# A change to a kernel

A Trainium2 kernel in raw Bass. Each change is traced through the code before it is run; then its result is given, and at the end why.

## The inputs

From the reference program:

~~~python
D_MODEL = 1024
BATCH = 1
SEQ = 512
DEPTH = 2
DEC_BATCH = 1
DEC_SEQ = 64
PAST_LEN = 512
CHUNK = 64
N_META = 16
Q_BLOCK = 128
N_EVEN = (DEPTH + 1) // 2
N_ODD = DEPTH // 2
HG_HEADS = 4
HG_DK = 128
HG_DV = 128
HG_QK = HG_HEADS * HG_DK
HG_VO = HG_HEADS * HG_DV
FOX_HEADS = 4
FOX_DH = 128
FOX_W = FOX_HEADS * FOX_DH
FOX_FORGET_INIT = 2.0
EVEN_IN = 2 * HG_QK + 2 * HG_VO + 3 * FOX_W + FOX_HEADS
EVEN_OUT = HG_VO + FOX_W
MLA_HEADS = 8
MLA_Q_LORA = 512
MLA_KV_LORA = 256
MLA_NOPE = 128
MLA_ROPE = 64
MLA_V = 128
ODD_IN = MLA_Q_LORA + MLA_KV_LORA + MLA_ROPE
ROPE_BASE = 10000.0
N_EXPERTS = 16
N_GROUPS = 4
EXPERTS_PER_GROUP = N_EXPERTS // N_GROUPS
TOP_K = 2
D_EXPERT = 256
ALPHA = (2 * DEPTH) ** 0.25
BETA = (8 * DEPTH) ** -0.25
LN_EPS = 1e-5
RMS_EPS = 1e-6
kernel_name = 'hybrid_streaming_encoder_step'
~~~

The reference program's inputs, by name, type and shape:

~~~text
x_prompt: float32 [1, 512, 1024]
x_sample: float32 [1, 64, 1024]
state_hgrn2: float32 [1, 1, 4, 128, 128]
cache_fox_k: float32 [1, 1, 512, 4, 128]
cache_fox_v: float32 [1, 1, 512, 4, 128]
cache_fox_logf: float32 [1, 1, 512, 4]
cache_mla_ckv: float32 [1, 1, 512, 256]
cache_mla_kpe: float32 [1, 1, 512, 64]
meta_tokens: float32 [16, 1024]
even_w_in: float32 [1, 1024, 3588]
hg_lb_logits: float32 [3, 512]
hg_norm_g: float32 [1, 4, 128]
fox_forget_bias: float32 [1, 4]
even_w_out: float32 [1, 1024, 1024]
mla_w_in: float32 [1, 1024, 832]
mla_q_norm_g: float32 [1, 512]
mla_kv_norm_g: float32 [1, 256]
mla_w_uq: float32 [1, 512, 1536]
mla_w_uk: float32 [1, 256, 8, 128]
mla_w_uv: float32 [1, 256, 8, 128]
mla_w_out: float32 [1, 1024, 1024]
ln_mix_g: float32 [2, 1024]
ln_mix_b: float32 [2, 1024]
ln_ffn_g: float32 [2, 1024]
ln_ffn_b: float32 [2, 1024]
router_w: float32 [1024, 16]
router_bias: float32 [16]
moe_w_gate: float32 [2, 16, 1024, 256]
moe_w_up: float32 [2, 16, 1024, 256]
moe_w_down: float32 [2, 16, 256, 1024]
~~~

## The kernel

This version passes the check below. Parts that the changes do not touch are left out, as marked.

~~~python
from contextlib import ExitStack
import numpy as np
import concourse.bass as bass
from concourse import mybir
F32 = mybir.dt.float32
BF16 = mybir.dt.bfloat16
I32 = mybir.dt.int32
ALU = mybir.AluOpType
ACT = mybir.ActivationFunctionType
AX = mybir.AxisListType.X
D = 1024
KD = D // 128
SEQ, NS, NM, PAST = 512, 64, 16, 512
TILES = [128, 128, 128, 128, NS + NM]
NT = len(TILES)
TOK = sum(TILES)
# ... lines 17 to 21 left out
NE, DE = 16, 256
ALPHA = 4.0 ** 0.25
LN_EPS, RMS_EPS = 1e-5, 1e-6
# ... lines 25 to 27 left out
SLOT = 2048
CAPS = [96, 96, 128, 96] * 4
BASE = [sum(CAPS[:e]) for e in range(NE)]
NX = sum(CAPS) // 128
NOV = 12
NSLOTS = (NX + NOV) * 128
BLOCKS = [[next(e for e in range(NE) if BASE[e] <= 128 * x + 32 * j < BASE[e] + CAPS[e]) for j in range(4)]
          for x in range(NX)]
LAST = [max(x for x in range(NX) if e in BLOCKS[x]) for e in range(NE)]
# ... lines 37 to 94 left out
    def __init__(self, sem, keys, step=1):
        self.sem = sem
# ... lines 97 to 102 left out
        self.eng, self.sem, self.n = eng, sem, 0
# ... lines 104 to 113 left out
def build_step(nc, const_where, consts, a, o):
    (y_prompt, y_sample, hg_prompt, fk_prompt, fv_prompt, flf_prompt, ckv_prompt, kpe_prompt,
     hg_sample, fk_sample, fv_sample, flf_sample, ckv_sample, kpe_sample) = o
    x_rows = [nc.dram_tensor(f"x_rows{s}", [TOK, D], F32).ap() for s in range(3)]
# ... lines 118 to 121 left out
    with ctx:
        def sb(name, shape, dt=F32):
            return ctx.enter_context(nc.sbuf_tensor(name, shape, dt))
        def sem(name):
            return ctx.enter_context(nc.semaphore(name))
        def signal(name, keys, step=1):
            return Signal(sem(name), keys, step)
# ... lines 129 to 137 left out
        ident, reset = const("ident"), const("reset")
# ... lines 139 to 144 left out
        ring = sb("ring", [128, 6 * SLOT])
        xr = sb("xr", [128, 2, D])
        rb = sb("rb", [128, 2, D])
        lng = sb("lng", [128, 2, D])
# ... lines 149 to 151 left out
        ARENA = 23808
        arena = sb("arena", [128, ARENA])
        cursor = [0]
        def col(n):
            c = cursor[0]
            cursor[0] += n
            assert cursor[0] <= 704
            return small[:, c:c + n]
        psum = [ctx.enter_context(nc.psum_tensor(f"pair{p}", [128, 1024], F32)) for p in range(4)]
# ... lines 161 to 233 left out
        yb = r4.take(2 * D).rearrange("p (b n) -> p b n", b=2)
        eg = r4.take(2 * 256).rearrange("p (b n) -> p b n", b=2)
        hb = r4.take(2 * 256).rearrange("p (b n) -> p b n", b=2)
        hT = r4.take(2 * 256).rearrange("p (b n) -> p b n", b=2)
# ... lines 238 to 248 stand in the diff
        one, neg_half = col(1), col(2)
        ebl = col(12).rearrange("p (b c) -> p b c", b=2)
        hstat = col(4)
        fb4 = vecs[:, 28:29]
        amax, nmax, rsum, rinv = col(3), col(3), col(3), col(3)
# ... lines 254 to 259 stand in the diff
        w_ff = vecs[:, 32 + KD * 32:].rearrange("p (k n) -> p k n", k=KD)
        lg = col(NT * NE).rearrange("p (i e) -> p i e", i=NT)
        sc_ = col(NT * NE).rearrange("p (i e) -> p i e", i=NT)
        mk = col(NT * NE).rearrange("p (i e) -> p i e", i=NT)
        sel1 = col(NT * NE).rearrange("p (i e) -> p i e", i=NT)
# ... lines 265 to 267 left out
        wts = col(2 * NT).rearrange("p (c i) -> p c i", c=2)
# ... lines 269 to 281 left out
        pair_of = {}
        alt = [0]
        def ticket(key, pair=None):
            if pair is None:
                pair = alt[0] % 2
                alt[0] += 1
            order[pair].append(key)
            pair_of[key] = pair
# ... lines 290 to 325 left out
        def plan_out(l):
            for i in range(NT):
                ticket(("wo", l, i))
                ticket(("T", 2 * l, i), 2)
            for g in range(2):
                ticket(("lp", l, g), 3)
                ticket(("lg", l, g), 3)
            ticket(("rk", l), 0)
# ... lines 334 to 341 stand in the diff
            if i + 1 < NT:
                ticket(("T", 1, i + 1), 2)
            ticket(("mi", i), 1 - i % 2)
            if i >= 1:
                ticket(("mt", i - 1), 2)
# ... lines 347 to 369 left out
        class Pairs:
            def __init__(self, what):
                self.of = [signal(f"pair{p}_{what}", order[p]) for p in range(4)]
            def sem(self, key):
                return self.of[pair_of[key]].sem
            def __getitem__(self, key):
                return self.of[pair_of[key]][key]
        pe_full = Pairs("full")
        ps_free = Pairs("free")
        before = {}
# ... lines 380 to 382 left out
        def claim(pe, key):
            if key in before:
                pe.wait_ge(*ps_free[before[key]])
            return psum[pair_of[key]]
        def filled(eng, key):
            eng.wait_ge(*pe_full[key])
            return psum[pair_of[key]]
# ... lines 390 to 452 left out
        sc_sb = signal("probs_scaled", list(range(N_ATT)))
        pz_sb = signal("prompt_probs_padded", [0, 1])
        vz_sb = signal("last_value_rows_zeroed", ["fox", "mla"])
        pez_sb = signal("rope_keys_padded", ["all"])
# ... lines 457 to 472 stand in the diff
        r_e = signal("router_exp_written", [0, 1])
        mk_sb = signal("expert_mask_written", [0, 1])
# ... lines 475 to 481 stand in the diff
        mi_st = [signal(f"mla_stored{b}", [(i, c) for i in range(b, NT, 2)
                                           for c in range(4 if i == 4 else 2)], 16) for b in range(2)]
        pt_sb = Written(lambda j: ("pt", j))
        qp_sb = signal("q_rope_written", list(range(NT)))
# ... lines 486 to 491 left out
        ALLX = [(l, x) for l in range(2) for x in range(NX)]
# ... lines 493 to 498 left out
        gu_ps = signal("gate_up_in_psum", ALLX)
        eg_sb = signal("gate_exp_ready", ALLX)
        h_sb = signal("hidden_written", ALLX)
        hT_ps = signal("hidden_transposed", ALLX)
        hT_sb = signal("hiddenT_written", ALLX)
# ... lines 504 to 510 stand in the diff
                                              "h", "ht", "hs", "dn", "y", "st", "turn")} for l in range(2)]
# ... lines 512 to 522 left out
        for name, slot, last in (("v", 2, ("v", 4)), ("f", 0, ("f", 3)), ("q", 4, ("q", 3)),
                                 ("g", 2, ("g", 4)), ("fq", 2, ("fq", 3)), ("fk", 0, ("fk", 4)),
                                 ("fv", 4, ("fv", 4))):
# ... lines 526 to 565 left out
        def mixed(k, i):
            src = mixT[:, k, :] if k < 4 else xT[:, k, :]
# ... lines 568 to 591 left out
        def _(sp):
            def load_item(n):
                name, slot, _, src, _, view = items[n]
# ... lines 595 to 614 left out
            for l in range(2):
# ... lines 616 to 631 left out
                sp.wait_ge(*pe_full[("lp", l, 1)])
                load_gate_up(l, 4)
                freed = [[e for e in range(NB, NE) if LAST[BEFORE[e]] == x] for x in range(NX)]
                for x in range(NX + 1):
# ... lines 636 to 639 left out
                    if x >= 1:
                        d = x - 1
                        sp.wait_ge(*dn_ps[(l, d)])
# ... lines 643 to 646 left out
                        sp.dma_start(y_rows[l][128 * d:128 * d + 128, :], yb[:, d % 2, :]).then_inc(y_st[d % 2].sem, 16)
# ... lines 648 to 655 left out
                with sp.Fori(0, NOV) as b:
                    with sp.If(count > b):
                        sp.wait_ge(*dn_ps[(l, NX - 1)])
# ... lines 659 to 662 left out
                        le = ex + l * NE
# ... lines 664 to 668 left out
                        sp.dma_start(y_rows[l][bass.ds(b * 128 + NX * 128, 128), :], yb[:, 0, :]
                                     ).then_inc(mk["st"], 16)
                        sp.wait_ge(mk["st"], b * 16 + 16)
                        sp.sem_inc(mk["turn"], 1)
                if l == 0:
                    sp.wait_ge(*cb_sb[(3, "first")])
# ... lines 675 to 680 stand in the diff
        def _(pool):
            zrow = xr[:, 1, :]
# ... lines 683 to 685 left out
            def inverse_root(dst, src, eps, done):
                P, n = src.shape
                chain(pool.tensor_scalar(src, src, eps, None, ALU.add))
                pool.tensor_tensor(dst, src, neg_half[0:P, 0:n], ALU.pow).then_inc(done.sem, 1)
# ... lines 690 to 695 left out
            for u, (h, i) in enumerate(units):
# ... lines 697 to 699 left out
                if u >= 2:
                    pool.wait_ge(*pe_full[("A", u - 2)])
                for n, L in enumerate(LEVELS):
                    both, mid = pairs(bn[:, h % 2, 0, 128 * i:128 * i + 128], L)
                    dst = gbuf[:, u % 2, n, :].rearrange("p (q s r) -> p q s r", s=2, r=L)
# ... lines 705 to 708 left out
                if u == 4:
                    for n in range(NOV):
                        pool.dma_start(y_all[128 * (NX + n):128 * (NX + n) + 128, :], zrow).then_inc(zero_st.sem, 16)
# ... lines 712 to 729 left out
            def store_rows(i, tile, prompt, sample, sm):
                for (lo, hi), dst in row_dst(i, prompt, sample):
                    pool.dma_start(dst, tile[lo:hi, :]).then_inc(sm, 16)
# ... lines 733 to 743 left out
            pool.dma_start(fp[:, 0:NM], lf[0:4, PAST + META0:PAST + TOK], allow_slow_non_contiguous=True).then_inc(lf_st.sem, 16)
            pool.dma_start(flf_sample[0, 0].rearrange("t h -> h t"), lf[0:4, PAST + SEQ:PAST + META0],
# ... lines 746 to 753 stand in the diff
                    pool.wait_ge(*r_mv[(s, i - 2)])
                elif s > 0:
                    pool.wait_ge(*r_mv[(s - 1, i if s == 2 else 4 - b)])
                if s == 0 and i < 4:
                    pool.dma_start(dst, xf[0][128 * i:128 * i + 128, :]).then_inc(sm, 16)
                elif s == 0:
                    pool.dma_start(dst[0:NS], xf[1][:, :]).then_inc(sm, 16)
                    pool.dma_start(dst[NS:NS + NM], xf[2][:, :]).then_inc(sm, 16)
                else:
                    pool.wait_ge(*x_st[b][(s - 1, i)])
                    pool.dma_start(dst[0:TILES[i]], x_rows[s - 1][128 * i:128 * i + TILES[i], :]).then_inc(sm, 16)
            def load_ln_params(s):
                gn, bnm = (("ln_mix_g", "ln_mix_b"), ("ln_ffn_g", "ln_ffn_b"))[s % 2]
                if s > 0:
                    pool.wait_ge(*r_sb[(s - 1, 4)])
                pool.dma_start(lng[:, 0, :], a[gn][s // 2].partition_broadcast(128)).then_inc(lng_in.sem, 16)
                pool.dma_start(lng[:, 1, :], a[bnm][s // 2].partition_broadcast(128)).then_inc(lng_in.sem, 16)
            def scale_row(s, i):
# ... lines 772 to 789 stand in the diff
                scale_row(s, i)
                store_row(s, i)
            def layer_norm_rows(s):
                if s % 2 == 0:
                    load_ln_params(s)
                    load_residual(s, 0)
# ... lines 796 to 803 stand in the diff
                    pool.indirect_dma_start(
                        yg[0:P, i, c, :], None, y_rows[l],
                        bass.IndirectOffsetOnAxis(ap=posi[0:P, c, i:i + 1], axis=0)).then_inc(yg_in[i].sem, 16)
            def experts(l):
                for b in range(2):
                    last = (2 * l, 4 if b == 0 else 3)
                    pool.wait_ge(*x_st[b][last])
                for e in range(NX):
# ... lines 812 to 815 left out
                        pool.wait_ge(*xgT_ps[(l, e - 2)])
                    pool.indirect_dma_start(
# ... lines 818 to 824 stand in the diff
                count = pool.value_load(ovi[0:1, 0:1], min_val=0, max_val=NOV)
                with pool.Fori(0, NOV) as b:
                    with pool.If(count > b):
                        pool.wait_ge(m["id"], b + 1)
                        pool.sem_inc(m["turn"], 1)
                        pool.indirect_dma_start(xg[:, 0, :], None, x_rows[2 * l],
                                                bass.IndirectOffsetOnAxis(ap=ovi[:, 2:3], axis=0)
                                                ).then_inc(m["xg"], 16)
                        pool.wait_ge(m["xg"], b * 16 + 16)
                        pool.wait_ge(m["st"], b * 16 + 16)
# ... lines 835 to 841 stand in the diff
            layer_norm_rows(0)
            experts(0)
# ... lines 844 to 848 left out
            for i in range(NT):
# ... lines 850 to 859 left out
                pool.wait_ge(*mi_ms[i])
# ... lines 861 to 865 left out
                pool.wait_ge(mi_st[b].sem, mi_st[b].total)
            pool.wait_ge(*pe_full[("qt", 4)])
# ... lines 868 to 874 stand in the diff
                P = TILES[i]
                ps = claim(pe, ("T", s, i))
                for k in range(KD):
                    last = pe.transpose(ps[:, 128 * k:128 * k + P], src[0:P, 128 * k:128 * k + 128], ident[0:P, 0:P])
                last.then_inc(pe_full.sem(("T", s, i)), 1)
            def to_tokens(key, i, w, n, chunks=KD, src=None, sl=None):
# ... lines 881 to 885 left out
                last.then_inc(pe_full.sem(key), 1)
            def to_features(key, w, src, ncol):
# ... lines 888 to 894 left out
                last.then_inc(pe_full.sem(key), 1)
# ... lines 896 to 904 left out
            last.then_inc(pe_full.sem(("f", 0)), 1)
# ... lines 906 to 1024 left out
            def att_scores(n):
# ... lines 1026 to 1038 left out
                done = 0
# ... lines 1040 to 1055 left out
                last.then_inc(pe_full.sem(("S", n)), 1)
            def att_transpose(n):
# ... lines 1058 to 1061 left out
                src, eye, R = probs_of(n), ident[0:P, 0:P], own_rows(i)
# ... lines 1063 to 1067 left out
            def att_values(n):
# ... lines 1069 to 1073 left out
                R = own_rows(i)
# ... lines 1075 to 1099 left out
            def out_and_experts(l):
# ... lines 1101 to 1104 left out
                for i in range(NT):
# ... lines 1106 to 1111 left out
                    last.then_inc(pe_full.sem(("wo", l, i)), 1)
# ... lines 1113 to 1128 left out
                last.then_inc(pe_full.sem(("rk", l)), 1)
# ... lines 1130 to 1135 left out
            def slot_tokens(l, g):
                ps = claim(pe, ("ix", l, g))
                for e in IX_GROUPS[g]:
                    pe.wait_ge(*oh_sb[(l, e)])
                    for i in range(NT):
# ... lines 1141 to 1157 stand in the diff
            def router_logits(l, g):
                tiles, lo, hi = ((range(4), 0, 512), (range(4, 5), 512, TOK))[g]
                pe.wait_ge(*evac[("T", 2 * l, tiles[-1])])
                partial_sums(("lp", l, g), rw, lo, hi)
                ps = claim(pe, ("lg", l, g))
# ... lines 1163 to 1165 left out
                last.then_inc(pe_full.sem(("lg", l, g)), 1)
# ... lines 1167 to 1212 left out
            def experts(l):
# ... lines 1214 to 1226 left out
                pe.wait_ge(*y_sa[(l, NX - 1)])
                pe.wait_ge(*y_sd[(l, NX - 1)])
                pe.wait_ge(*ix_sb[(l, LAST_IX)])
                count = pe.value_load(ovi[0:1, 0:1], min_val=0, max_val=NOV)
                with pe.Fori(0, NOV) as b:
                    with pe.If(count > b):
# ... lines 1233 to 1249 left out
                        for k in range(2):
                            last = pe.transpose(psum[3][:, 128 * k:128 * k + 128], hb[:, 0, 128 * k:128 * k + 128], ident)
                        last.then_inc(m["ht"], 1)
                        pe.wait_ge(m["hs"], b + 1)
                        for half in range(2):
                            for k in range(2):
# ... lines 1256 to 1261 stand in the diff
                P = TILES[i]
                pe.wait_ge(*mi_sb[i])
                ps = claim(pe, ("mt", i))
                for k in range(4):
                    pe.transpose(ps[:, 128 * k:128 * k + P], cqb[0:P, i % 2, 128 * k:128 * k + 128], ident[0:P, 0:P])
                for k in range(2):
                    pe.transpose(ps[:, 512 + 128 * k:512 + 128 * k + P], cvb[0:P, i % 2, 128 * k:128 * k + 128], ident[0:P, 0:P])
                pe.transpose(ps[:, 768:768 + P], kpb[0:P, i % 2, :], ident[0:P, 0:P]).then_inc(pe_full.sem(("mt", i)), 1)
            pe.wait_ge(*r_sb[(1, 0)])
            transpose_tile(1, 0, rb[:, 0, :])
            for i in range(NT):
# ... lines 1273 to 1275 left out
                for w, lo, n in ((wq, 0, 512), (wkv, 512, 320)):
# ... lines 1277 to 1279 left out
                    if lo == 0 and i + 1 < NT:
                        pe.wait_ge(*r_sb[(1, i + 1)])
                        transpose_tile(1, i + 1, rb[:, (i + 1) % 2, :])
                last.then_inc(pe_full.sem(("mi", i)), 1)
# ... lines 1284 to 1286 left out
            for j in range(4):
# ... lines 1288 to 1290 left out
                last.then_inc(pe_full.sem(("pt", j)), 1)
            pe.wait_ge(*state_in["q_rope"])
            def rope_t(i):
# ... lines 1294 to 1298 left out
                last.then_inc(pe_full.sem(("qt", i)), 1)
            for i in range(NT):
# ... lines 1301 to 1309 left out
                last.then_inc(pe_full.sem(("qp", i)), 1)
# ... lines 1311 to 1314 left out
            for g in range(2):
# ... lines 1316 to 1322 left out
                for j in range(9):
                    ps = claim(pe, ("mv", g, j))
                    P = TILES[j] if j < 5 else 128
                    src = ckT[:, :, 128 * j:128 * j + P] if j < 5 else ckpT[:, :, 128 * (j - 5):128 * (j - 5) + 128]
# ... lines 1327 to 1329 left out
                    last.then_inc(pe_full.sem(("mv", g, j)), 1)
                pe.wait_ge(*qt_sb[4])
                pe.wait_ge(*mvs_sb[(g, 8)])
                pe.wait_ge(*qn_sb[(g, 3)])
                pe.wait_ge(*kn_sb[(g, 3)])
# ... lines 1335 to 1342 stand in the diff
            copy = act.copy
            act.dma_start(head0["f"], w_in_d["f0"]).then_inc(f0_in.sem, 16)
# ... lines 1345 to 1351 left out
            def q_copy(h):
                if h >= 2:
                    last = ("A", 5 * (h - 2) + 4)
                    act.wait_ge(*pe_full[last])
                copy(token_halves(qk[:, h % 2, 1, 0:TOK]), token_halves(filled(act, ("q", h)))).then_inc(ps_free.sem(("q", h)), 1)
            def f_exp(h):
                if h >= 1:
                    act.wait_ge(*b_sb[h - 1])
                act.activation(token_halves(ft[:, 0, 0:TOK]), token_halves(filled(act, ("f", h))), ACT.Exp, scale=-1.0).then_inc(ps_free.sem(("f", h)), 1)
# ... lines 1361 to 1363 left out
            def b_steps(h):
                b = h % 2
                act.wait_ge(*b_sb[h])
                act.mul(bn[:, b, 0, :], bn[:, b, 1, :], -1.0).then_inc(nb_sb.sem, 1)
# ... lines 1368 to 1380 left out
            def unit_b(u):
# ... lines 1382 to 1390 left out
                st = hstat[0:P, 2 * b:2 * b + 1]
# ... lines 1392 to 1397 left out
            def copy_scaled(dst, key, n, scale):
                ps = filled(act, key)
                src = ps[:, 0:n] if n <= 512 else token_halves(ps)
# ... lines 1401 to 1458 left out
            def att_exp(n):
# ... lines 1460 to 1463 left out
                dst = probs_of(n)[0:P, k0:W]
# ... lines 1465 to 1468 left out
                if kind == "fox":
                    act.activation(dst, dst, ACT.Exp, bias=nmax[0:P, b:b + 1],
                                              accum_out=rsum[0:P, b:b + 1]).then_inc(ex_fox.sem, 1)
                else:
                    act.wait_ge(*pe_full[("PT", n - 3)])
                    start, _ = score_parts(i)
                    src = psum[pair_of[("S", n)]][0:P, start:start + W - k0]
                    filled(act, ("S", n))
                    act.activation(dst, src, ACT.Exp, bias=nmax[0:P, b:b + 1],
                                              accum_out=rsum[0:P, b:b + 1]).then_inc(ps_free.sem(("S", n)), 1)
# ... lines 1479 to 1492 left out
            def out_and_experts(l):
                for i in range(NT):
                    evac_tile(2 * l, i)
                    if i >= 3:
                        lo, hi = ((0, 512), (512, TOK))[i - 3]
                        key = ("lp", l, i - 3)
                        copy(lpart[:, lo:hi], filled(act, key)[:, 0:hi - lo]).then_inc(ps_free.sem(key), 1)
                act.wait_ge(*lg_sb[(l, 1)])
                act.activation(sc_, lg, ACT.Exp, scale=-1.0).then_inc(r_e.sem, 1)
                def rows_copy(e):
# ... lines 1503 to 1505 left out
                    copy(xgT[:, e % 2, 0:4, :], psum[0][:, 0:512].rearrange("p (k n) -> p k n", k=4)).then_inc(xgT_sa.sem, 1)
                rows_copy(0)
                for e in range(NX + 1):
                    if e < NX:
# ... lines 1510 to 1512 left out
                        lo = 512 * (e % 2)
# ... lines 1514 to 1519 stand in the diff
                            act.wait_ge(*y_st[(e - 1) % 2][(l, e - 3)])
                        copy(yb[:, (e - 1) % 2, 0:512], psum[2][:, 0:512]).then_inc(y_sa.sem, 1)
# ... lines 1522 to 1524 left out
                with act.Fori(0, NOV) as b:
# ... lines 1526 to 1537 stand in the diff
                ps = filled(act, ("mt", j))
                cs = slice(128 * j, 128 * j + P)
# ... lines 1540 to 1543 left out
                for v in range(2):
                    half = slice(64 * v, 64 * v + 64)
# ... lines 1546 to 1550 left out
            for i in range(NT):
                if i + 1 < NT:
                    evac_tile(1, i + 1)
                if i < NT:
# ... lines 1555 to 1558 left out
                    if i >= 1:
                        act.wait_ge(*mi_ms[i - 1])
                    act.activation(squares[0:P, 0:QL], ps[0:P, 0:QL], ACT.Square, scale=QL ** -0.5, accum_out=mst[0:P, b, 0:1])
                    act.activation(squares[0:P, QL:QL + KVL], ps[0:P, QL:QL + KVL], ACT.Square, scale=KVL ** -0.5,
                                   accum_out=mst[0:P, b, 1:2]).then_inc(mi_ms.sem, 1)
# ... lines 1564 to 1571 left out
            def rope_copy(j):
                P, key = TILES[j], ("qt", j)
                act.mul(qpT[:, :, 128 * j:128 * j + P],
                             filled(act, key)[:, 0:512].rearrange("p (k t) -> p k t", k=4)[:, :, 0:P], SC_MLA).then_inc(ps_free.sem(key), 1)
# ... lines 1576 to 1580 left out
            for g in range(2):
# ... lines 1582 to 1591 left out
                if g == 0:
                    for b in range(2):
                        act.wait_ge(mi_st[b].sem, mi_st[b].total)
                    act.wait_ge(*pe_full[("qt", 4)])
                for j in range(9):
                    P, key = (TILES[j] if j < 5 else 128), ("mv", g, j)
                    if j == 4:
                        act.wait_ge(*vz_sb["mla"])
# ... lines 1600 to 1605 stand in the diff
            tt, ts, stt, copy = dve.tensor_tensor, dve.tensor_scalar, dve.scalar_tensor_tensor, dve.tensor_copy
            def bc(v, n):
                return v.unsqueeze(len(v.shape)).to_broadcast(list(v.shape) + [n])
# ... lines 1609 to 1614 left out
            tt(tl, tl, mx4.unsqueeze(1).to_broadcast([128, 3, 4]), ALU.subtract).then_inc(lb_done.sem, 1)
# ... lines 1616 to 1626 left out
            def f_steps(h):
# ... lines 1628 to 1633 left out
                if h >= 2:
                    last = ("A", 5 * (h - 2) + 4)
                    dve.wait_ge(*pe_full[last])
                chain(tt(qk[:, b, 0, 0:TOK], f2, f1, ALU.mult))
                ts(f0, f1, omlb[:, h:h + 1], lb[:, h:h + 1], ALU.mult, ALU.add).then_inc(f_sig.sem, 1)
# ... lines 1639 to 1729 left out
            def att_max(n):
# ... lines 1731 to 1735 left out
                src = filled(dve, key)[0:P, start:start + W - k0]
# ... lines 1737 to 1745 left out
                else:
                    dve.tensor_reduce(nmax[0:P, b:b + 1], src, AX, ALU.max, negate=True).then_inc(mx_sb.sem, 1)
            def att_scale(n):
                nb, P, k0 = att_rows(att_units[n][2])
                b, rows = n % 3, probs_of(n)[0:P, k0:80 + 128 * nb]
                dve.wait_ge(*ex_sb[n])
                chain(dve.reciprocal(rinv[0:P, b:b + 1], rsum[0:P, b:b + 1]))
                ts(rows, rows, rinv[0:P, b:b + 1], None, ALU.mult).then_inc(sc_sb.sem, 1)
            def att_own(n):
# ... lines 1755 to 1758 left out
                R = own_rows(att_units[n][2])
                copy(pT[0:R, n % 2, 512:512 + P], ps[0:R, 0:P]).then_inc(pT_b.sem, 1)
            def att_out(n):
# ... lines 1762 to 1764 left out
                dst = mixed((4 if kind == "fox" else 0) + h, i)
                copy(dst, psum[pair_of[("PT", n)]][:, 256:256 + P]).then_inc(ps_free.sem(("PT", n)), 1)
# ... lines 1767 to 1784 left out
            def layer_norm_tile(s, i):
                l, P, b = s // 2, TILES[i], i % 2
                r, src = rb[0:P, b, :], rb[0:P, b, :]
                if (s, i) > (0, 1):
                    ps_, pi = (s, i - 2) if i >= 2 else (s - 1, 4 if b == 0 else 3)
# ... lines 1790 to 1815 stand in the diff
            f80 = lambda v: v.rearrange("p i e -> p (i e)")
            over_i = lambda v: v.unsqueeze(1).to_broadcast([128, NT, v.shape[1]])
            def router(l):
                n20 = lambda v: v.rearrange("p i (g j) -> p (i g) j", j=4)
                S = [f80(r)[:, 0:20] for r in R]
# ... lines 1821 to 1864 left out
            def slots_and_weights(l):
                for c, sel in ((0, sel1), (1, R[4])):
                    chain(tt(R[3], sel, sc_, ALU.mult))
                    chain(dve.tensor_reduce(wts[:, c, :], R[3], AX, ALU.add))
                chain(tt(t5a, wts[:, 0, :], wts[:, 1, :], ALU.add))
# ... lines 1870 to 1877 stand in the diff
                    chain(stt(ovn, cnt, m, ovn, ALU.is_gt, ALU.add))
                chain(dve.tensor_tensor_scan(ovend, const("ones")[:, 0:NE], ovn, 0.0, ALU.mult, ALU.add))
                copy(ovi[:, 0:1], ovend[:, NE - 1:NE])
                chain(tt(cnt, ovend, ovn, ALU.subtract))
                chain(ts(cnt, cnt, 128.0, float(NX * 128), ALU.mult, ALU.add))
# ... lines 1883 to 1900 left out
            def slot_tokens(l, g):
# ... lines 1902 to 1905 left out
                stt(slotf[:, es], ps[:, es, 0], 128.0, slotf[:, es], ALU.mult, ALU.add).then_inc(ps_free.sem(key), 1)
                dve.wait_ge(*ps_free[key])
                copy(sloti[:, es], slotf[:, es]).then_inc(ix_sb.sem, 1)
            def experts(l):
                def rows_copy(e):
# ... lines 1911 to 1913 left out
                    copy(xgT[:, e % 2, 4:8, :], psum[0][:, 512:1024].rearrange("p (k n) -> p k n", k=4)).then_inc(xgT_sd.sem, 1)
# ... lines 1915 to 1993 left out
            def logits_copy(l, g):
                key = ("lg", l, g)
                P, lo, hi = ((128, 0, 4), (TILES[4], 4, 5))[g]
                src = filled(dve, key)[0:P, 512:512 + NT * NE].rearrange("p (i e) -> p i e", i=NT)
# ... lines 1998 to 2024 left out
            def combine_tile(i):
                P = TILES[i]
                acc, second = yg[0:P, i, 0, :], yg[0:P, i, 1, :]
# ... lines 2028 to 2032 left out
            def combined_stats(i):
                P, b = TILES[i], i % 2
                acc, st = yg[0:P, i, 0, :], lst[0:P, b, :]
# ... lines 2036 to 2045 left out
            def combined_norm(i):
# ... lines 2047 to 2050 left out
                dve.wait_ge(*cb_sb[(i, "centred")])
                dve.wait_ge(*r_rs[(1, i)])
                stt(rb[0:P, b, :], yg[0:P, i, 0, :], lrs[0:P, b, 1:2], lng[0:P, 1, :],
                    ALU.mult, ALU.add).then_inc(r_sb.sem, 1)
# ... lines 2055 to 2059 left out
            dve.wait_ge(*r_sb[(1, 0)])
# ... lines 2061 to 2073 left out
            for i in range(NT):
# ... lines 2075 to 2080 left out
                if i >= 2:
                    dve.wait_ge(*pe_full[("qt", i - 2)])
# ... lines 2083 to 2088 left out
                tt(out[:, :, 0, :], v(0), v(1), ALU.subtract)
                tt(out[:, :, 1, :], v(2), v(3), ALU.add).then_inc(qp_sb.sem, 1)
            dve.wait_ge(*qp_sb[NT - 1])
            pad_probs()
# ... lines 2093 to 2100 stand in the diff
        'ln_mix_b', 'ln_ffn_g', 'ln_ffn_b', 'moe_w_gate_up', 'moe_w_down']
_L = NM + SEQ
_OUTS = [(1, SEQ, D), (1, NS, D), (1, 1, HH, DH, DH), (1, 1, _L, FH, DH), (1, 1, _L, FH, DH), (1, 1, _L, FH),
         (1, 1, _L, KVL), (1, 1, _L, ROPE), (1, 1, HH, DH, DH), (1, 1, NS, FH, DH), (1, 1, NS, FH, DH),
         (1, 1, NS, FH), (1, 1, NS, KVL), (1, 1, NS, ROPE)]
def kernel(**inputs):
# ... lines 2107 to 2112 left out
    rows = lambda w: np.asarray(w).reshape(-1, 128, w.shape[-1]).transpose(1, 0, 2)
# ... lines 2114 to 2144 left out
~~~

## The check

Each version is built for the chip and then run in the instruction-level simulator with its race detector on. The run must end, and the outputs must be finite and agree with the reference within bounds. A version can fail by a data race, a semaphore race, a deadlock, NaN or inf, wrong values, a read of memory that it has not written, or a refusal by the build. The simulator fills memory that was never written with NaN and refuses most reads of bytes that still belong to an earlier tile.

## Change 1, to the kernel above

~~~diff
--- before.py
+++ after.py
@@ -238,11 +238,13 @@
         oneh = r4.take(2 * 5 * 64).bitcast(BF16).rearrange("p (b i t) -> p b i t", b=2, i=NT)
         yg = Region(yg_at).take(2 * NT * D).rearrange("p (i c n) -> p i c n", i=NT, c=2)
         wdiag = ring[:, 0:2 * NT * 128].rearrange("p (i c t) -> p i c t", i=NT, c=2)
-        adiag = ring[:, 2 * NT * 128:2 * NT * 128 + 128]
+        x_last = ring[:, 2 * NT * 128:2 * NT * 128 + D]
         x_far = [arena[:, lo:lo + D] for lo in (0, 3552)]
         assert 3552 + D <= yg_at
         qng = r4.take(QL + KVL)
         def residual(s, i):
+            if s == 3 and i == 4:
+                return x_last
             return x_far[i - 2] if s % 2 == 1 and i in (2, 3) else xr[:, i % 2, :]
         lb, omlb, tl = col(4), col(4), vecs[:, 0:12].rearrange("p (j c) -> p j c", j=3)
         mx4, se4 = col(4), col(4)
@@ -254,6 +256,9 @@
         lst = col(24).rearrange("p (b c) -> p b c", b=2)
         lmv = col(4).rearrange("p (b c) -> p b c", b=2)
         lrs = col(4).rearrange("p (b c) -> p b c", b=2)
+        fmv = col(2 * NT).rearrange("p (i c) -> p i c", c=2)
+        frs, fnm = col(NT), col(NT)
+        FINAL = [4, 0, 1, 2, 3]
         mst = col(8).rearrange("p (b c) -> p b c", b=2)
         rbias = vecs[:, 12:28]
         rw = vecs[:, 32:32 + KD * 32].rearrange("p (k n) -> p k n", k=KD)
@@ -334,8 +339,8 @@
             for g in range(len(IX_GROUPS)):
                 ticket(("ix", l, g), 3)
             if l == 1:
-                for i in range(NT):
-                    ticket(("cb", l, i))
+                for i, pair in enumerate((0, 1, 3, 2)):
+                    ticket(("cb", l, i), pair)
         plan_out(0)
         ticket(("T", 1, 0), 2)
         for i in range(NT):
@@ -457,16 +462,16 @@
         pT_a = signal("pT_blocks_written", list(range(N_ATT)))
         pT_b = signal("pT_own_written", list(range(N_ATT)))
         oT_ps = signal("oT_in_psum", list(range(N_ATT)))
-        lnk = [(s, i) for s in range(4) for i in range(NT)]
+        lnk = [(s, i) for s in range(3) for i in range(NT)] + [(3, i) for i in FINAL]
         xr_in = [signal(f"residual_loaded{i}", [(s, i, c) for s in range(4)
                                                 for c in range(2 if (s == 0 and i == 4) else 1)], 16)
                  for i in range(NT)]
         wd_sb = signal("weight_diagonals_written", [1])
         cb_sb = signal("token_rows_combined", [(i, w) for i in range(NT) for w in ("first", "both", "centred")])
-        r_mv = signal("ln_stats_ready", lnk)
+        r_mv = signal("ln_stats_ready", lnk[:3 * NT] + [(3, 4), (3, 3)])
         r_rs = signal("ln_scale_ready", lnk)
         r_sb = signal("ln_written", lnk)
-        x_st = [signal(f"rows_stored{b}", [(s, i) for s in range(4) for i in range(b, NT, 2)], 16)
+        x_st = [signal(f"rows_stored{b}", [(s, i) for s in range(3) for i in range(b, NT, 2)], 16)
                 for b in range(2)]
         lng_in = signal("ln_params_loaded", list(range(4)), 32)
         lg_sb = Written(lambda k: ("lg", *k))
@@ -475,7 +480,7 @@
         rt_sb = signal("router_done", [0, 1])
         oh_sb = signal("onehots_written", [(l, x) for l in range(2) for x in range(NX)])
         ix_sb = signal("slot_tokens_written", [(l, g) for l in range(2) for g in range(len(IX_GROUPS))])
-        mi_ms = signal("mla_mean_squares_ready", list(range(NT)))
+        mi_ms = signal("mla_mean_squares_then_final_stats_ready", list(range(NT)) + [("final", i) for i in range(3)])
         mi_a = signal("mla_rms_ready", list(range(NT)))
         mi_sb = signal("mla_latents_written", list(range(NT)))
         mt_sb = Written(lambda i: ("mt", i))
@@ -504,7 +509,8 @@
         dn_ps = signal("down_in_psum", ALLX)
         y_sa = signal("expert_out_written_act", ALLX)
         y_sd = signal("expert_out_written_dve", ALLX)
-        y_st = [signal(f"expert_out_stored{b}", [le for le in ALLX if le[1] % 2 == b], 16) for b in range(2)]
+        y_st = [signal(f"expert_out_stored{b}", [le for le in ALLX if le[1] % 2 == b]
+                       + ([("final", i) for i in FINAL] if b == 0 else []), 16) for b in range(2)]
         yg_in = [signal(f"token_rows_gathered{i}", [0, 1], 32) for i in range(NT)]
         c_dve, c_act, c_pool = sem("dve_steps"), sem("act_steps"), sem("pool_steps")
         ov = [{k: sem(f"ov_{k}{l}") for k in ("cnt", "oh", "ix", "id", "xg", "tx", "xt", "w", "gu", "ex",
@@ -675,6 +681,11 @@
                     sp.dma_start(uqr, uq_d[:, :, 0:MH * ROPE]).then_inc(state_in.sem, 16)
                     for n in range(n_items0 + 4, len(items)):
                         load_item(n)
+            for i in FINAL:
+                sp.wait_ge(*r_sb[(3, i)])
+                rows = yg[:, i, 0, :]
+                dst = y_prompt[0, 128 * i:128 * i + 128, :] if i < 4 else y_sample[0]
+                sp.dma_start(dst, rows if i < 4 else rows[0:NS, :]).then_inc(y_st[0].sem, 16)
             for s in (st_hg, fv_st, lf_st, fk_st, *mi_st, *x_st, *y_st):
                 sp.wait_ge(s.sem, s.total)
         @block.gpsimd
@@ -746,8 +757,10 @@
                            allow_slow_non_contiguous=True).then_inc(lf_st.sem, 16)
             def load_residual(s, i):
                 b, dst, sm = i % 2, residual(s, i), xr_in[i].sem
-                if s % 2 == 1 and i == 4:
-                    pool.wait_ge(*(pe_full[("cb", 1, 0)] if s == 3 else cb_sb[(0, "first")]))
+                if s == 3 and i == 4:
+                    pool.wait_ge(*dn_ps[(1, LAST[12])])
+                elif s == 1 and i == 4:
+                    pool.wait_ge(*cb_sb[(0, "first")])
                 elif s % 2 == 1 and i >= 2:
                     pool.wait_ge(*dn_ps[(s // 2, LAST[10])])
                 elif i >= 2:
@@ -772,18 +785,13 @@
                 P, b = TILES[i], i % 2
                 pool.wait_ge(*r_mv[(s, i)])
                 inverse_root(lrs[0:P, b, 1:2], lmv[0:P, b, 1:2], LN_EPS / ALPHA ** 2 if s == 1 else LN_EPS, r_rs)
-                if i + 3 < NT and s % 2 == 1:
-                    gather_rows(s // 2, i + 3)
+                if i + 3 < NT and s == 1:
+                    gather_rows(0, i + 3)
             def store_row(s, i):
                 P = TILES[i]
                 pool.wait_ge(*r_sb[(s, i)])
                 t = rb[:, i % 2, :]
-                if s < 3:
-                    pool.dma_start(x_rows[s][128 * i:128 * i + P, :], t[0:P, :]).then_inc(x_st[i % 2].sem, 16)
-                elif i < 4:
-                    pool.dma_start(y_prompt[0, 128 * i:128 * i + 128, :], t).then_inc(x_st[i % 2].sem, 16)
-                else:
-                    pool.dma_start(y_sample[0], t[0:NS, :]).then_inc(x_st[i % 2].sem, 16)
+                pool.dma_start(x_rows[s][128 * i:128 * i + P, :], t[0:P, :]).then_inc(x_st[i % 2].sem, 16)
                 if i + 2 < NT and s % 2 == 0:
                     load_residual(s, i + 2)
             def layer_norm_row(s, i):
@@ -796,8 +804,6 @@
                     load_residual(s, 1)
                 for i in range(NT):
                     layer_norm_row(s, i)
-                    if s == 3 and i == 0:
-                        load_residual(s, 4)
             def gather_rows(l, i):
                 P = TILES[i]
                 for c in range(2):
@@ -818,7 +824,7 @@
                         xg[:, e % 2, :], None, x_rows[2 * l],
                         bass.IndirectOffsetOnAxis(ap=sloti[:, e:e + 1], axis=0)).then_inc(xg_in[e % 2].sem, 16)
                 load_ln_params(2 * l + 1)
-                for i in range(4):
+                for i in range(4 + l):
                     load_residual(2 * l + 1, i)
                 m = ov[l]
                 pool.wait_ge(*xgT_ps[(l, NX - 1)])
@@ -835,7 +841,7 @@
                 pool.wait_ge(*zero_st["all"])
                 for x in (NX - 2, NX - 1):
                     pool.wait_ge(*y_st[x % 2][(l, x)])
-                for i in range(3):
+                for i in (range(3) if l == 0 else FINAL[:4]):
                     gather_rows(l, i)
             pool.wait_ge(*zero_st["all"])
             pool.wait_ge(*g_sb[4])
@@ -868,7 +874,14 @@
             pool.memset(mv_[64:128, 4, :], 0.0).then_inc(vz_sb.sem, 1)
             layer_norm_rows(2)
             experts(1)
-            layer_norm_rows(3)
+            def final_scale(i):
+                P = TILES[i]
+                pool.wait_ge(*(r_mv[(3, i)] if i >= 3 else mi_ms[("final", i)]))
+                inverse_root(frs[0:P, i:i + 1], fmv[0:P, i, 1:2], LN_EPS / ALPHA ** 2, r_rs)
+            final_scale(4)
+            gather_rows(1, 3)
+            for i in range(4):
+                final_scale(i)
         @block.tensor
         def _(pe):
             def transpose_tile(s, i, src):
@@ -1141,17 +1154,18 @@
                         last = pe.matmul(ps[:, 512 + 2 * e:514 + 2 * e], oneh[:, e % 2, i, :], tok2[:, i, :],
                                          start=(i == 0), stop=(i == NT - 1))
                 last.then_inc(pe_full.sem(("ix", l, g)), 1)
-            def combine(l, i):
-                P, s = TILES[i], 2 * l + 1
-                ps = claim(pe, ("cb", l, i))
-                pe.wait_ge(*wd_sb[l])
-                pe.wait_ge(*xr_in[i][(s, i, 0)])
-                pe.wait_ge(*yg_in[i][l])
+            def residual_rows(i):
+                ps = claim(pe, ("cb", 1, i))
+                pe.wait_ge(*xr_in[i][(3, i, 0)])
                 for half in (slice(0, 512), slice(512, 1024)):
-                    pe.matmul(ps[0:P, half], adiag[0:P, 0:P], residual(s, i)[0:P, half], start=True, stop=False)
-                    pe.matmul(ps[0:P, half], wdiag[0:P, i, 0, 0:P], yg[0:P, i, 0, half], start=False, stop=False)
-                    last = pe.matmul(ps[0:P, half], wdiag[0:P, i, 1, 0:P], yg[0:P, i, 1, half], start=False, stop=True)
-                last.then_inc(pe_full.sem(("cb", l, i)), 1)
+                    pe.matmul(ps[:, half], ident, residual(3, i)[:, half], start=True, stop=False)
+            def expert_rows(i):
+                ps = psum[pair_of[("cb", 1, i)]]
+                pe.wait_ge(*yg_in[i][1])
+                for half in (slice(0, 512), slice(512, 1024)):
+                    for c in range(2):
+                        last = pe.matmul(ps[:, half], wdiag[:, i, c, :], yg[:, i, c, half], start=False, stop=(c == 1))
+                last.then_inc(pe_full.sem(("cb", 1, i)), 1)
             def normed_tile(l, i):
                 pe.wait_ge(*r_sb[(2 * l, i)])
                 transpose_tile(2 * l, i, rb[:, i % 2, :])
@@ -1256,6 +1270,7 @@
                                 last = pe.matmul(psum[2][:, 512 * half:512 * half + 512], hT[:, 0, 128 * k:128 * k + 128],
                                                  dn[:, k, 512 * half:512 * half + 512], start=(k == 0), stop=(k == 1))
                         last.then_inc(m["dn"], 1)
+                        pe.wait_ge(m["y"], b + 1)
             out_and_experts(0)
             wq, wkv = weights(pe, "mi0"), weights(pe, "mi1")
             def latents_t(i):
@@ -1335,8 +1350,11 @@
                 pe.wait_ge(*knp_sb[(g, 3)])
                 attention(20 + 20 * g, 40 + 20 * g)
             out_and_experts(1)
-            for i in range(NT):
-                combine(1, i)
+            for i in range(4):
+                residual_rows(i)
+            pe.wait_ge(*wd_sb[1])
+            for i in range(4):
+                expert_rows(i)
         @block.scalar
         def _(act):
             chain = Chain(act, c_act)
@@ -1514,6 +1532,11 @@
                         act.activation(eg[:, e % 2, :], psum[1][:, lo:lo + 256], ACT.Exp, scale=-1.0).then_inc(eg_sb.sem, 1)
                     if e + 1 < NX:
                         rows_copy(e + 1)
+                    if e == NX and l == 1:
+                        for i in range(4):
+                            for c in range(2):
+                                last = act.mul(wdiag[:, i, c, :], ident, wts[:, c, i:i + 1])
+                        last.then_inc(wd_sb.sem, 1)
                     if e >= 1:
                         act.wait_ge(*dn_ps[(l, e - 1)])
                         if e >= 3:
@@ -1526,12 +1549,6 @@
                     with act.If(count > b):
                         act.wait_ge(m["gu"], b + 1)
                         act.activation(eg[:, 0, :], psum[1][:, 0:256], ACT.Exp, scale=-1.0).then_inc(m["ex"], 1)
-                if l == 1:
-                    act.mul(adiag, ident, ALPHA)
-                    for i in range(NT):
-                        for c in range(2):
-                            last = act.mul(wdiag[:, i, c, :], ident, wts[:, c, i:i + 1])
-                    last.then_inc(wd_sb.sem, 1)
             out_and_experts(0)
             def latents_copy(j):
                 P = TILES[j]
@@ -1600,6 +1617,14 @@
                     copy(mv_[0:P, j, :], filled(act, key)[0:P, 0:512]).then_inc(ps_free.sem(key), 1)
                 attention(20 + 20 * g, 40 + 20 * g)
             out_and_experts(1)
+            for i in range(3):
+                ps, scratch = filled(act, ("cb", 1, i))[:, :], arena[:, D + D * (i % 2):2 * D + D * (i % 2)]
+                if i == 2:
+                    act.wait_ge(*mi_ms[("final", 0)])
+                chain(act.activation(scratch, ps, ACT.Identity, scale=1.0 / D, accum_out=fmv[:, i, 0:1]))
+                chain(act.mul(fnm[:, i:i + 1], fmv[:, i, 0:1], -(D ** -0.5)))
+                act.activation(scratch, ps, ACT.Square, scale=D ** -0.5, bias=fnm[:, i:i + 1],
+                               accum_out=fmv[:, i, 1:2]).then_inc(mi_ms.sem, 1)
         @block.vector
         def _(dve):
             chain = Chain(dve, c_dve)
@@ -1790,26 +1815,17 @@
                     dve.wait_ge(*x_st[b][(ps_, pi)])
                     if ps_ < 3:
                         dve.wait_ge(*pe_full[("T", ps_, pi)])
-                if s % 2 == 0:
-                    key = ("wo", l, i)
-                    dve.wait_ge(*xr_in[i][(s, i, 1 if (s == 0 and i == 4) else 0)])
-                    stt(r, xr[0:P, b, :], ALPHA, filled(dve, key)[0:P, :], ALU.mult, ALU.add).then_inc(ps_free.sem(key), 1)
-                    dve.wait_ge(*ps_free[key])
-                else:
-                    key = ("cb", l, i)
-                    src = filled(dve, key)[0:P, :]
+                key = ("wo", l, i)
+                dve.wait_ge(*xr_in[i][(s, i, 1 if (s == 0 and i == 4) else 0)])
+                stt(r, xr[0:P, b, :], ALPHA, filled(dve, key)[0:P, :], ALU.mult, ALU.add).then_inc(ps_free.sem(key), 1)
+                dve.wait_ge(*ps_free[key])
                 st = lst[0:P, b, :]
                 dve.bn_stats(st[:, 0:6], src[:, 0:512])
                 chain(dve.bn_stats(st[:, 6:12], src[:, 512:1024]))
                 dve.bn_aggr(lmv[0:P, b, :], st).then_inc(r_mv.sem, 1)
                 dve.wait_ge(*lng_in[s])
                 dve.wait_ge(*r_mv[(s, i)])
-                centred = stt(r, src, lmv[0:P, b, 0:1], lng[0:P, 0, :], ALU.subtract, ALU.mult)
-                if s % 2 == 1:
-                    centred.then_inc(ps_free.sem(key), 1)
-                    dve.wait_ge(*ps_free[key])
-                else:
-                    chain(centred)
+                chain(stt(r, src, lmv[0:P, b, 0:1], lng[0:P, 0, :], ALU.subtract, ALU.mult))
                 dve.wait_ge(*r_rs[(s, i)])
                 stt(r, r, lrs[0:P, b, 1:2], lng[0:P, 1, :], ALU.mult, ALU.add).then_inc(r_sb.sem, 1)
             R = [rtile(n) for n in range(10)]
@@ -1870,8 +1886,7 @@
                 chain(ts(t5a, t5a, 1e-37, None, ALU.max))
                 chain(dve.reciprocal(t5a, t5a))
                 chain(tt(wts, wts, t5a.unsqueeze(1).to_broadcast([128, 2, NT]), ALU.mult))
-                if l == 0:
-                    chain(ts(wts, wts, 1.0 / ALPHA, None, ALU.mult))
+                chain(ts(wts, wts, 1.0 / ALPHA, None, ALU.mult))
                 chain(tt(cnt, cnt, const("caps"), ALU.subtract))
                 chain(ts(ovn, cnt, 0.0, None, ALU.is_gt))
                 for m in (128.0, 256.0, 384.0):
@@ -2093,8 +2108,38 @@
             attention(20, 40)
             attention(40, 60)
             out_and_experts(1)
-            for i in range(NT):
-                layer_norm_tile(3, i)
+            def final_stats(i, src):
+                P = TILES[i]
+                st = lst[0:P, i % 2, :]
+                dve.bn_stats(st[:, 0:6], src[:, 0:512])
+                chain(dve.bn_stats(st[:, 6:12], src[:, 512:1024]))
+                dve.bn_aggr(fmv[0:P, i, :], st).then_inc(r_mv.sem, 1)
+            def final_norm(i, src, stats, done):
+                P = TILES[i]
+                rows = yg[0:P, i, 0, :]
+                dve.wait_ge(*stats)
+                centred = stt(rows, src, fmv[0:P, i, 0:1], lng[0:P, 0, :], ALU.subtract, ALU.mult)
+                if done is None:
+                    chain(centred)
+                else:
+                    centred.then_inc(ps_free.sem(done), 1)
+                    dve.wait_ge(*ps_free[done])
+                dve.wait_ge(*r_rs[(3, i)])
+                stt(rows, rows, frs[0:P, i:i + 1], lng[0:P, 1, :], ALU.mult, ALU.add).then_inc(r_sb.sem, 1)
+            P = TILES[4]
+            acc, second = yg[0:P, 4, 0, :], yg[0:P, 4, 1, :]
+            dve.wait_ge(*lng_in[3])
+            dve.wait_ge(*xr_in[4][(3, 4, 0)])
+            dve.wait_ge(*yg_in[4][1])
+            chain(stt(acc, acc, wts[0:P, 0, 4:5], x_last[0:P, :], ALU.mult, ALU.add))
+            chain(stt(acc, second, wts[0:P, 1, 4:5], acc, ALU.mult, ALU.add))
+            final_stats(4, acc)
+            final_norm(4, acc, r_mv[(3, 4)], None)
+            for i in range(4):
+                ps = filled(dve, ("cb", 1, i))[:, :]
+                if i == 3:
+                    final_stats(i, ps)
+                final_norm(i, ps, r_mv[(3, 3)] if i == 3 else mi_ms[("final", i)], ("cb", 1, i))
 _INS = ['x_prompt', 'x_sample', 'x_t', 'vectors', 'state_hgrn2', 'cache_fox_k', 'cache_fox_v', 'cache_fox_logf', 'cache_mla_ckv',
         'cache_mla_kpe', 'meta_tokens', 'even_w_in', 'hg_norm_g', 'even_w_out',
         'mla_w_in', 'mla_q_norm_g', 'mla_kv_norm_g', 'mla_w_uq', 'mla_w_uk', 'mla_w_uv', 'mla_w_out', 'ln_mix_g',
~~~

### Trace

1. Hunks, in order.
- `adiag` is replaced by `x_last` = ring[1280:2304]. `residual(3,4)` returns it.
- New columns: `fmv` (10), `frs` (5), `fnm` (5), and `FINAL = [4,0,1,2,3]`.
- Tickets `cb` cover four tiles on pairs 0, 1, 3, 2.
- `lnk`, `r_mv`, `x_st`, `mi_ms` and `y_st[0]` get new key lists.
- SP stores the final rows out of `yg`.
- Pool: tile 4's residual is loaded early, gathers run 4, 0, 1, 2 and then 3, and `final_scale` is new.
- PE: `combine` is split into `residual_rows` and `expert_rows`, and a wait on `m["y"]` is added in the overflow loop.
- ACT: `wdiag` is written at e == NX, before the overflow loop; final statistics are added for tiles 0 to 2.
- DVE: the odd branch leaves `layer_norm_tile`, `wts` is scaled by 1/ALPHA in both layers, and the final norms are new.

2. Arithmetic. Before, LN ran on ALPHA·x + y with eps. Now it runs on x + y/ALPHA, from `ident` and `wts` scaled by 1/ALPHA, with eps `LN_EPS / ALPHA ** 2`. The two are equal. On ACT, Identity with scale 1/D accumulates the mean. `fnm` = −mean·D^-0.5, and Square of x·D^-0.5 + fnm accumulates the variance. Values agree.

3. Does any signal count disagree with its increments?
- `r_mv`: 15 keys, then (3,4), (3,3). DVE calls `final_stats(4, ...)` and then `final_stats(3, ...)`, in that order.
- `r_rs`: Pool scales 4, 0, 1, 2, 3, as in `lnk`. `r_sb`: DVE norms run in the same order.
- `mi_ms`: five keys plus three, all from ACT, i = 0, 1, 2.
- `x_st` stops at s = 2, and `store_row` no longer has an s = 3 store.
- `y_st[0]` gains five stores of 16. Pool's earlier wait for (1,12) precedes gather 4, which precedes `r_sb[(3,4)]`, so no final store can fill that count. The five share a semaphore in flight, but only the total is waited on afterwards, which is sound for DMAs finishing out of order.

4. `x_last` bytes. CAPS sum to 1664, so NX = 13. Expert 12 covers 1248 to 1343, so LAST[12] = 10. `load_residual(3, 4)` waits `dn_ps[(1, 10)]` and then `x_st[0][(2,4)]` before reading x_rows[2]. The columns cross the 2048 boundary into slot 1. The ring's other two-slot items ("f" 0, "g" 2, "q" 4) suggest an expert's gate-up fills slots 0 and 1. The line mapping expert 12 to slot 0 is left out, so this rests on the consistent wait.

5. `wdiag` = ring[0:1280] is now written at e == 13. Just before, at e = 12, ACT ran `act.wait_ge(*dn_ps[(l, e - 1)])`, i.e. dn_ps 11, later than the dn_ps 10 that frees expert 12's bytes. Is `wts` ready? The gathers feeding block 11 follow `ix_sb`, incremented by DVE in `slot_tokens`, while `wts` is finished by chained steps in `slots_and_weights`; where the two functions are called is not shown. The earlier ACT read of `wts` also stood after experts. Could the overflow weight load overwrite `wdiag` or `x_last`? SP's destination (lines 659 to 668) is left out. This stays an open risk; no printed line shows a collision.

6. PSUM reuse. Tile i uses psum 0, 1, 3, 2, and `residual_rows(3)` writes psum[2]. In overflow, DVE reads psum[2] for the result after `m["dn"]`. Could PE overwrite it? The new `pe.wait_ge(m["y"], b + 1)` stands after the `dn` increment. SP's store in each turn has to follow that copy too; the copy waits for `m["dn"]`, which PE increments before this wait, so the wait can be met without a cycle. With count 0, `y_sa` and `y_sd` for NX−1 are waited on beforehand. psum[3] was read before `hs`, which PE waits for. Reads of psum[1] precede the hidden rows, which PE transposes.

7. Accumulation. Each tile has two halves of 512 fp32, one bank each. `residual_rows` opens each with start=True; `expert_rows` adds with start=False and stops at c = 1. The Trainium skill's PSUM page says a first_mm clears the bits of its own bank × quadrants. Four tiles on four pairs are eight different banks, so no open group clears another's.

8. Is there a two-engine PSUM conflict at the end? ACT reads pair 0 twice and then increments `mi_ms`; DVE waits `mi_ms[("final", 0)]` before reading pair 0. Tiles 1 and 2 do the same on pairs 1 and 3. Tile 3 (pair 2) is read by DVE alone. ACT on one pair beside DVE on another touches different banks.

9. ACT scratch = arena[1024:2048] and [2048:3072], disjoint from x_far at 0:1024 and 3552:4576. `yg_at` is at least 4576. The first write follows `pe_full` of cb 0, after all PE expert work including overflow. Inside a tile, chain orders Identity, the mul and Square; tile 2 waits `mi_ms[("final", 0)]` before reusing buffer 0. No hazard on one engine remains.

10. Tile 4 on DVE. `x_last`, gathers and `lng` are each waited on. The two stt steps are chained. `fmv[:,4,:]` is signalled by `r_mv`. Pool alters only column 1 while DVE reads column 0. All operands start at partition 0, so the quadrants match.

11. `yg` rows. `final_norm(i)` overwrites yg[:, i, 0] after `filled` on cb i, signalled by the last matmul reading that tile. The skill's PE page says matmuls complete in program order, so both halves have been read. SP stores after `r_sb`, and nothing rewrites the rows. Gather 4 now comes earlier, after the last `y_st` waits and the overflow `st` waits; experts' work has ended by then.

12. Deadlock? Gather 3 waits on `final_scale(4)`, which needs `r_mv[(3,4)]`, and so only gather 4 and loads already issued. PE holds at `expert_rows(3)` until gather 3; DVE's tile 4 does not need PE. ACT and DVE then go through 0, 1, 2 while Pool supplies `r_rs`. No cycle.

13. Space: 20 more columns against the 704 assert. The total cannot be formed from the printed lines.

14. Weighing. No fault follows from the printed lines. The riskiest new access is the early `wdiag` write: `dn_ps` 11 orders it after expert 12, and the hidden overflow load target could upset it. The forecast is a pass.

Verdict before the run: it passes the check (chance of passing: 75 in 100).

### Result

The version passed the check. It also gave the right result on a Trainium2 chip.

## Why change 1 passed

A near version failed with a data race:

~~~text
RaceCondition: Single-core race (core 0)
WRITE(arena) without proper synchronization with prior op WRITE(arena) which is Activation instruction #513, but this WRITE is only synchronized with Activation instructions through #512.
Prior Instruction I-7498 : ACT Activation wait:S[act_steps]>=3 out=[dt.float32@arena_set+1024:[[23808, 128], [1, 1024]], dt.float32@small_set+80:[[704, 128], [1, 1]]] in=[dt.float32@pair0_set:[[1024, 128], [1, 1024]], dt.float32@small_set+94:[[704, 128], [1, 1]], 0.03125, 0] func=ActivationFunctionType.Square  update:S[mla_mean_squares_then_final_stats_ready]++1
[cut]
~~~

From that version to this one:

~~~diff
--- before.py
+++ after.py
@@ -1618,7 +1618,8 @@
                 attention(20 + 20 * g, 40 + 20 * g)
             out_and_experts(1)
-            scratch = arena[:, D:2 * D]
             for i in range(3):
-                ps = filled(act, ("cb", 1, i))[:, :]
+                ps, scratch = filled(act, ("cb", 1, i))[:, :], arena[:, D + D * (i % 2):2 * D + D * (i % 2)]
+                if i == 2:
+                    act.wait_ge(*mi_ms[("final", 0)])
                 chain(act.activation(scratch, ps, ACT.Identity, scale=1.0 / D, accum_out=fmv[:, i, 0:1]))
                 chain(act.mul(fnm[:, i:i + 1], fmv[:, i, 0:1], -(D ** -0.5)))
~~~

`scratch` receives only a discarded elementwise output, but it is still a write. The accesses of one tile are chained, yet nothing orders the last one, the `Square`, before the next tile's `Identity`: it only increments `mi_ms.sem`, and `chain` does not cover it.

The near version used one `scratch = arena[:, D:2 * D]` for three tiles. Its message names the earlier write: a `Square` at arena+1024 reading `pair0`, tile 0's pair, as Activation instruction #513. The later write is synchronized only through #512. It is not named; it is likely tile 1's `Identity`, the next write of those bytes.

Here tile 1 writes arena[2048:3072], apart from tile 0's arena[1024:2048]. Tile 2 returns to the first buffer, and `act.wait_ge(*mi_ms[("final", 0)])` stands before its `Identity`; that signal is the increment on tile 0's `Square`. Tile 1's buffer is not used again in the loop.

The deciding rule comes from the message: the checker does not take ACT's program order as ordering two writes of the same bytes; a wait that covers the earlier instruction's completion, or an explicit drain, is needed. The pages call ACT's queue strict FIFO and say same-engine waits are often required. The near version on a chip: not run.

The trace in hindsight. Step 9 decided it: the disjoint scratch buffers and tile 2's wait on `mi_ms[("final", 0)]` are exactly what separates this version from the near one; the chain inside a tile, which it also names, is in both. Step 14 ranked the early `wdiag` write as riskier, on lines left out. Step 4's slot mapping, step 5's overflow load target and the placement of `slots_and_weights`, and step 13's column total also rested on unprinted lines; the build settles the column total, and the checker and the chip found no fault from the others in the runs made.

To carry over. When a loop on one engine writes a throwaway output to a reused buffer, find the wait that orders each pass's last write before the next write of the same bytes; a signal that only other engines wait on does not by itself do it.
